# Second half of a batched diagonal softmax: exponentials of most columns computed before the last rows arrive, then rescaled at the end

A Trainium2 kernel in Tile, reviewed for correctness before it was run.

## The reference

~~~python
import numpy as np
def setup_inputs():
    B, N, D = 8, 4096, 512
    return {
        "x": np.random.randn(B, N, D).astype(np.float32),
        "y": np.random.randn(B, N, D).astype(np.float32),
    }
def reference(x, y):
    gram = np.matmul(x, y.transpose(0, 2, 1))
    diag = np.diagonal(gram, axis1=1, axis2=2)
    diag = diag - diag.max(axis=-1, keepdims=True)
    exp = np.exp(diag)
    return (exp / exp.sum(axis=-1, keepdims=True)).astype(np.float32)
import numpy as _np_drawn
_drawn = setup_inputs
def setup_inputs():
    _np_drawn.random.seed(257031952)
    return _drawn()
~~~

## The kernel before

This version passed the check below.

~~~python
from contextlib import ExitStack
import concourse.bass as bass
import concourse.tile as tile
from concourse import bass_utils, mybir
from concourse import bass_isa
from concourse._compat import with_exitstack
@with_exitstack
def kernel_body(
    ctx: ExitStack,
    tc: tile.TileContext,
    x: bass.AP,
    y: bass.AP,
    out: bass.AP,
):
    nc = tc.nc
    ctx.enter_context(tc.manual_schedule())
    f32 = mybir.dt.float32
    Alu = mybir.AluOpType
    Act = mybir.ActivationFunctionType
    X = mybir.AxisListType.X
    B, N, D = x.shape
    P = nc.NUM_PARTITIONS
    G = 32
    Q = P // G
    C = N // G
    R = 32
    H = R // 2
    K = 6
    W = 2
    F = H + 1
    L = 9
    E = 64
    V = 5 * D // 8
    U = D - V
    S = B // Q * (C // R)
    xv = x.rearrange("(s b) (j c) d -> s (b j) c d", b=Q, j=G)
    yv = y.rearrange("(s b) (j c) d -> s (b j) c d", b=Q, j=G)
    ov = out.rearrange("(s b) (j c) -> s (b j) c", b=Q, j=G)
    big = ctx.enter_context(tc.tile_pool(name="big", bufs=1))
    small = ctx.enter_context(tc.tile_pool(name="small", bufs=1))
    big.tile([P, E // 2], f32, name="lead")
    xflat = [big.tile([P, R * D + E], f32, name=f"xs{i}") for i in range(2)]
    yflat = big.tile([P, R * D + E], f32, name="ys")
    xs = [t[:, : R * D].rearrange("p (r d) -> p r d", d=D) for t in xflat]
    ys = yflat[:, : R * D].rearrange("p (r d) -> p r d", d=D)
    side = big.tile([P, K, D], f32, name="side")
    diag = [small.tile([P, C + 2 * i], f32, name=f"diag{i}") for i in range(B // Q)]
    res = [small.tile([P, C], f32, name=f"res{i}") for i in range(B // Q)]
    def columns(t, r0, n):
        c0 = t % (C // R) * R + r0
        return slice(c0, c0 + n)
    def rows(t, r0, n):
        return xs[t % 2][:, r0 : r0 + n, :]
    def dots_of(t, r0, n):
        return diag[t * R // C][:, columns(t, r0, n)]
    def load_x(t, r0, n):
        nc.sync.dma_start(out=rows(t, r0, n), in_=xv[t * R // C, :, columns(t, r0, n), :])
    def load_y(t, r0, n):
        nc.sync.dma_start(out=ys[:, r0 : r0 + n, :], in_=yv[t * R // C, :, columns(t, r0, n), :])
    def products(t, r0, n, yt):
        xt = rows(t, r0, n)
        nc.vector.tensor_tensor(out=xt, in0=xt, in1=yt, op=Alu.mult)
    def sums(t, r0, n):
        nc.vector.tensor_reduce(out=dots_of(t, r0, n), in_=rows(t, r0, n), axis=X, op=Alu.add)
    def sums_act(t, r0, n):
        for r in range(r0, r0 + n):
            row = xs[t % 2][:, r, :]
            nc.scalar.activation(out=row, in_=row, func=Act.Copy, accum_out=dots_of(t, r, 1))
    def dot(xt, yt, out):
        nc.vector.scalar_tensor_tensor(
            out=xt, in0=xt, scalar=1.0, in1=yt, op0=Alu.mult, op1=Alu.mult, accum_out=out
        )
    def dots(t, r0, n):
        for r in range(r0, r0 + n):
            dot(xs[t % 2][:, r, :], ys[:, r, :], dots_of(t, r, 1))
    def over_quadrant(name, column, op, negate=False):
        got = small.tile([P, 1], f32, name=name)
        nc.vector.tensor_reduce(
            out=got, in_=column.to_broadcast([P, G]), axis=X, op=op, negate=negate, apply_transpose=True
        )
        return got
    def largest(out, d):
        nc.vector.tensor_reduce(out=out, in_=d, axis=X, op=Alu.max)
    def exps(i, d):
        mxp = small.tile([P, 1], f32, name=f"mxp{i}")
        largest(mxp, d)
        nmx = over_quadrant(f"nmx{i}", mxp, Alu.max, negate=True)
        sump = small.tile([P, 1], f32, name=f"sump{i}")
        nc.scalar.activation(out=res[i], in_=diag[i][:, :C], func=Act.Exp, bias=nmx, scale=1.0, accum_out=sump)
        return sump
    def normalize(i, sump):
        total = over_quadrant(f"sum{i}", sump, Alu.add)
        rc = small.tile([P, 1], f32, name=f"rc{i}")
        nc.vector.reciprocal(out=rc, in_=total)
        nc.vector.tensor_single_scalar(out=res[i], in_=res[i], scalar=rc, op=Alu.mult)
    nc.scalar.preload_act_table(Act.Exp)
    nc.vector.addr_align(128, offset=0, max_nops=0)
    nc.scalar.addr_align(128, offset=0, max_nops=0)
    nc.vector.memset(yflat[:, R * D : R * D + 1], 1.0)
    nc.sync.drain()
    nc.sync.drain()
    for t in range(S - 2):
        load_x(t, 0, R)
        load_y(t, 0, R)
        nc.scalar.activation(out=side, in_=ys[:, R - K :, :], func=Act.Copy)
        if t == C // R:
            normalize(0, sump)
        products(t, 0, R - K, ys[:, : R - K, :])
        products(t, R - K, K, side)
        sums(t, 0, R - W)
        sums_act(t, R - W, W)
        if t == C // R - 1:
            sump = exps(0, diag[0])
    t = S - 2
    load_x(t, 0, R)
    load_y(t, 0, R)
    spare = rows(t + 1, R - L, L)
    nc.scalar.activation(out=spare, in_=ys[:, F - L : F, :], func=Act.Copy)
    products(t, 0, F - L, ys[:, : F - L, :])
    products(t, F - L, L, spare)
    products(t, F, R - F, ys[:, F:, :])
    sums(t, R - W, W)
    sums_act(t, 0, R - W)
    largest(diag[1][:, C + 1 :], diag[1][:, : C - 2 * R])
    t += 1
    chained = xflat[t % 2][:, R * D : R * D + 1]
    late = R * D - V
    upto = {load_x: 0, load_y: 0}
    done = 0
    for load, n in (
        (load_x, H - 1), (load_y, F), (load_x, 8), (load_y, 9), (load_x, 6), (load_y, 3), (load_y, 1)
    ):
        load(t, upto[load], n)
        upto[load] += n
        both = min(upto.values())
        dots(t, done, both - done)
        done = both
        if done == F:
            largest(diag[1][:, C : C + 1], diag[1][:, C - 2 * R : C - R + H])
    first = (R - 3) * D
    xt = xflat[t % 2]
    xrow = xv[t * R // C].rearrange("p c d -> p (c d)")
    end = ((t % (C // R)) + 1) * R * D
    nc.sync.dma_start(out=xt[:, first : late], in_=xrow[:, end - R * D + first : end - V])
    dots(t, done, 1)
    load_y(t, R - 2, 1)
    dots(t, R - 2, 1)
    load_y(t, R - 1, 1)
    dot(xt[:, late - U : late], yflat[:, late - U : late], chained)
    nc.sync.dma_start(out=xt[:, late : R * D], in_=xrow[:, end - V : end])
    dot(xt[:, late : R * D + 1], yflat[:, late : R * D + 1], dots_of(t, R - 1, 1))
    met = small.tile([P, C - R], f32, name="met")
    nc.scalar.activation(out=met, in_=diag[1][:, : C - R], func=Act.Copy)
    for p, n in ((0, H), (H, H), (2 * H, H), (3 * H, H), (4 * H, 2 * H), (6 * H, 2 * H)):
        nc.sync.dma_start(out=ov[0, p : p + n, :], in_=res[0][p : p + n, :])
    normalize(1, exps(1, diag[1][:, C - R + H :]))
    nc.scalar.dma_start(out=ov[1], in_=res[1])
_INS = ['x', 'y']
_OUTS = [((8, 4096), 'float32')]
def kernel(**inputs):
    import numpy as _np
    import concourse.bacc as _bacc
    import concourse.tile as _tile
    from concourse import mybir as _mybir
    from concourse.bass_utils import run_bass_kernel_spmd as _run
    nc = _bacc.Bacc("TRN2", target_bir_lowering=False, num_devices=1)
    arrays, args = {}, []
    for name in _INS:
        a = _np.ascontiguousarray(inputs[name])
        if a.dtype.kind in "iu":
            a = a.astype(_np.int64)
        arrays[f"in_{name}_dram"] = a
        args.append(nc.dram_tensor(f"in_{name}_dram", a.shape, _mybir.dt.from_np(a.dtype), kind="ExternalInput").ap())
    for i, (shape, dtype) in enumerate(_OUTS):
        dt = _mybir.dt.from_np(_np.dtype(dtype))
        args.append(nc.dram_tensor(f"out_{i}_dram", shape, dt, kind="ExternalOutput").ap())
    with _tile.TileContext(nc) as tc:
        kernel_body(tc, *args)
    r = _run(nc, [arrays], core_ids=[0])
    got = tuple(r.results[0][f"out_{i}_dram"] for i in range(len(_OUTS)))
    return got[0]
~~~

## The change

The change shortens the tail after the last load for the second group of four batches. Once the first 112 columns of dot products are known, their quadrant maximum is kept as an extra column of `diag[1]`, and their exponentials and partial sum are computed while the remaining rows stream in. At the end one small exponential over the last 16 columns plus the kept maximum yields both the late weights and the correction factor for the early ones. A weighted sum then gives the denominator, and the final scaling is split between VectorE and ScalarE. Five rows of the last tile also move from fused dots on VectorE to a product followed by a ScalarE sum.

~~~diff
--- before.py
+++ after.py
@@ -31,8 +31,10 @@
     L = 9
     E = 64
     V = 5 * D // 8
     U = D - V
+    M = 5
+    Z = C - R + H
     S = B // Q * (C // R)
     xv = x.rearrange("(s b) (j c) d -> s (b j) c d", b=Q, j=G)
     yv = y.rearrange("(s b) (j c) d -> s (b j) c d", b=Q, j=G)
     ov = out.rearrange("(s b) (j c) -> s (b j) c", b=Q, j=G)
@@ -43,10 +45,11 @@
     yflat = big.tile([P, R * D + E], f32, name="ys")
     xs = [t[:, : R * D].rearrange("p (r d) -> p r d", d=D) for t in xflat]
     ys = yflat[:, : R * D].rearrange("p (r d) -> p r d", d=D)
     side = big.tile([P, K, D], f32, name="side")
-    diag = [small.tile([P, C + 2 * i], f32, name=f"diag{i}") for i in range(B // Q)]
-    res = [small.tile([P, C], f32, name=f"res{i}") for i in range(B // Q)]
+    diag = [small.tile([P, C + i], f32, name=f"diag{i}") for i in range(B // Q)]
+    res = [small.tile([P, C + i], f32, name=f"res{i}") for i in range(B // Q)]
+    weights = small.tile([P, C - Z + 1], f32, name="weights")
     def columns(t, r0, n):
         c0 = t % (C // R) * R + r0
         return slice(c0, c0 + n)
     def rows(t, r0, n):
@@ -72,32 +75,57 @@
         )
     def dots(t, r0, n):
         for r in range(r0, r0 + n):
             dot(xs[t % 2][:, r, :], ys[:, r, :], dots_of(t, r, 1))
-    def over_quadrant(name, column, op, negate=False):
-        got = small.tile([P, 1], f32, name=name)
+    def over_quadrant(name, column, op, negate=False, got=None):
+        if got is None:
+            got = small.tile([P, 1], f32, name=name)
         nc.vector.tensor_reduce(
             out=got, in_=column.to_broadcast([P, G]), axis=X, op=op, negate=negate, apply_transpose=True
         )
         return got
     def largest(out, d):
         nc.vector.tensor_reduce(out=out, in_=d, axis=X, op=Alu.max)
-    def exps(i, d):
-        mxp = small.tile([P, 1], f32, name=f"mxp{i}")
+    def exp(i, cols, bias, accum=None):
+        nc.scalar.activation(
+            out=res[i][:, cols], in_=diag[i][:, cols], func=Act.Exp, bias=bias, scale=1.0, accum_out=accum
+        )
+    def maximum(i, d, got=None):
+        mxp = small.tile([P, 1], f32, name=f"mxp{i}{d.shape[1]}")
         largest(mxp, d)
-        nmx = over_quadrant(f"nmx{i}", mxp, Alu.max, negate=True)
-        sump = small.tile([P, 1], f32, name=f"sump{i}")
-        nc.scalar.activation(out=res[i], in_=diag[i][:, :C], func=Act.Exp, bias=nmx, scale=1.0, accum_out=sump)
-        return sump
-    def normalize(i, sump):
+        return over_quadrant(f"mx{i}{d.shape[1]}", mxp, Alu.max, negate=got is None, got=got)
+    def inverse(i, sump):
         total = over_quadrant(f"sum{i}", sump, Alu.add)
         rc = small.tile([P, 1], f32, name=f"rc{i}")
         nc.vector.reciprocal(out=rc, in_=total)
+        return rc
+    def normalize(i, sump):
+        rc = inverse(i, sump)
         nc.vector.tensor_single_scalar(out=res[i], in_=res[i], scalar=rc, op=Alu.mult)
+    def exps_early(i):
+        level = diag[i][:, C : C + 1]
+        maximum(i, diag[i][:, :Z], got=level)
+        nmx = small.tile([P, 1], f32, name="nmx_early")
+        nc.scalar.activation(out=nmx, in_=level, func=Act.Copy, scale=-1.0)
+        exp(i, slice(0, Z), nmx, weights[:, C - Z : C - Z + 1])
+    def finish(i):
+        late = slice(Z, C + 1)
+        exp(i, late, maximum(i, diag[i][:, late]))
+        sump = small.tile([P, 1], f32, name="sump_late")
+        parts = small.tile([P, C - Z + 1], f32, name="parts")
+        nc.vector.scalar_tensor_tensor(
+            out=parts, in0=res[i][:, late], scalar=1.0, in1=weights, op0=Alu.mult, op1=Alu.mult, accum_out=sump
+        )
+        rc = inverse(i, sump)
+        nc.vector.tensor_scalar(
+            out=res[i][:, :Z], in0=res[i][:, :Z], scalar1=res[i][:, C : C + 1], scalar2=rc, op0=Alu.mult, op1=Alu.mult
+        )
+        nc.scalar.activation(out=res[i][:, Z:C], in_=res[i][:, Z:C], func=Act.Copy, scale=rc)
     nc.scalar.preload_act_table(Act.Exp)
     nc.vector.addr_align(128, offset=0, max_nops=0)
     nc.scalar.addr_align(128, offset=0, max_nops=0)
     nc.vector.memset(yflat[:, R * D : R * D + 1], 1.0)
+    nc.vector.memset(weights[:, : C - Z], 1.0)
     nc.sync.drain()
     nc.sync.drain()
     for t in range(S - 2):
         load_x(t, 0, R)
@@ -109,9 +137,10 @@
         products(t, R - K, K, side)
         sums(t, 0, R - W)
         sums_act(t, R - W, W)
         if t == C // R - 1:
-            sump = exps(0, diag[0])
+            sump = small.tile([P, 1], f32, name="sump0")
+            exp(0, slice(0, C), maximum(0, diag[0]), sump)
     t = S - 2
     load_x(t, 0, R)
     load_y(t, 0, R)
     spare = rows(t + 1, R - L, L)
@@ -120,9 +149,8 @@
     products(t, F - L, L, spare)
     products(t, F, R - F, ys[:, F:, :])
     sums(t, R - W, W)
     sums_act(t, 0, R - W)
-    largest(diag[1][:, C + 1 :], diag[1][:, : C - 2 * R])
     t += 1
     chained = xflat[t % 2][:, R * D : R * D + 1]
     late = R * D - V
     upto = {load_x: 0, load_y: 0}
@@ -132,12 +160,16 @@
     ):
         load(t, upto[load], n)
         upto[load] += n
         both = min(upto.values())
+        if both and not done:
+            products(t, 0, M, ys[:, :M, :])
+            sums_act(t, 0, M)
+            done = M
         dots(t, done, both - done)
         done = both
         if done == F:
-            largest(diag[1][:, C : C + 1], diag[1][:, C - 2 * R : C - R + H])
+            exps_early(1)
     first = (R - 3) * D
     xt = xflat[t % 2]
     xrow = xv[t * R // C].rearrange("p c d -> p (c d)")
     end = ((t % (C // R)) + 1) * R * D
@@ -148,14 +180,12 @@
     load_y(t, R - 1, 1)
     dot(xt[:, late - U : late], yflat[:, late - U : late], chained)
     nc.sync.dma_start(out=xt[:, late : R * D], in_=xrow[:, end - V : end])
     dot(xt[:, late : R * D + 1], yflat[:, late : R * D + 1], dots_of(t, R - 1, 1))
-    met = small.tile([P, C - R], f32, name="met")
-    nc.scalar.activation(out=met, in_=diag[1][:, : C - R], func=Act.Copy)
     for p, n in ((0, H), (H, H), (2 * H, H), (3 * H, H), (4 * H, 2 * H), (6 * H, 2 * H)):
         nc.sync.dma_start(out=ov[0, p : p + n, :], in_=res[0][p : p + n, :])
-    normalize(1, exps(1, diag[1][:, C - R + H :]))
-    nc.scalar.dma_start(out=ov[1], in_=res[1])
+    finish(1)
+    nc.scalar.dma_start(out=ov[1], in_=res[1][:, :C])
 _INS = ['x', 'y']
 _OUTS = [((8, 4096), 'float32')]
 def kernel(**inputs):
     import numpy as _np
~~~

## The check

The check is the build for the chip, then a run in the instruction-level simulator with its race detector on. The run must end, and the outputs must be finite and agree with the reference within bounds. The ways it can end:

A. it passes
B. a data race: two accesses to the same memory (SBUF, PSUM or DRAM) that nothing orders, a PSUM bank conflict among them
C. a semaphore race: a wait that different increments can meet, or an increment or clear that is not ordered with a wait and can change what the wait sees
D. deadlock or hang: instructions wait on each other for ever, whether the build finds the cycle, the simulator stops, or the run times out
E. NaN or inf turns up in an output or on the way
F. wrong values: finite, but they differ from the reference by more than the check allows
G. a read of memory that was never written or still holds another tile's data, or an access out of bounds
H. the build refuses the kernel: no space, an operand or instruction that the hardware rules do not allow, or a check of the builder such as low-precision accumulation
I. the chip stops the program with an error

## The review, before the run

Constants: C=128, R=32, H=16, F=17, M=5, Z=112, S=8. `diag[1]` and `res[1]` have 129 columns; `weights` and `parts` have 17.

**Last-tile loop, trip by trip.** (x, y) loaded goes (15,0), (15,17), (23,17), (23,26), (29,26), (29,29), (29,30). On the second trip `if both and not done` fires once: products and ScalarE sums for rows 0–4, then `dots(t, 5, 10)`. The third trip does rows 15–16 and `done == F` fires once. Later trips cover rows 17–28, and rows 29–31 follow the loop as before. Every row is summed exactly once.

**Early columns complete.** `maximum(i, diag[i][:, :Z], got=level)` reads columns 0–111. Columns 0–95 come from t=4..6, and 96–111 are rows 0–15 of t=7, all issued earlier. Some were written by ScalarE (`sums_act`), so VectorE waits on ScalarE. Those sums need only products earlier in VectorE's order, so there is no cycle.

**`level`.** With `got` given, `negate` is False, so column 128 holds the positive quadrant maximum. `nmx_early` is its negative through `Act.Copy, scale=-1.0`. ScalarE applies scale before the function, so the sign is right. Later dots write columns 113–127, disjoint from the early exponential's reads of 0–111 and from column 128.

**`weights`.** The memset fills columns 0–15. The early exponential's `accum_out` fills column 16, `weights[:, C - Z : C - Z + 1]`. All 17 are written before the weighted sum. The old `sump` was also fresh, so `accum_out` overwrites and needs no seed.

**`finish`.** `late` covers 112–128, so its maximum includes `level`; the quadrant reduce returns the negated global maximum. `res[1][:, 128]` becomes exp(level − max), at most 1. The weighted sum is late terms plus factor × early sum, which is the right denominator. Columns 0–111 are multiplied by factor and `rc`; 112–127 by `rc`. Nothing overflows, and if the early maximum is global the factor is exp(0).

**Ordering at the end.** VectorE writes `res[1][:, :112]` while reading column 128; ScalarE writes 112–127. These are disjoint. The ScalarE-issued output DMA reads both parts, and the framework gives it dependencies on both writers. Removing `met` removes no needed order: it was a dead copy, and the late exponential reads only VectorE-written columns.

**Buffers used again.** `spare` (`xs[1]` rows 23–31) is reloaded only after its product. Rows 0–4 are multiplied in place and then summed by ScalarE; nothing reloads them. `chained` sits past the row data and is untouched.

**Names and slots.** Tile names are `mxp0128`, `mxp1112`, `mxp117`, `mx0128` and `mx117`; none collide in a one-buffer pool. The local `late` in `finish` shadows the outer integer harmlessly.

**Space.** The big pool takes 209,792 bytes per partition. The Trainium skill's SBUF page gives about 208 KiB (212,992) usable. With 32-byte padding the small pool goes from 2,784 to 2,688 bytes, so the total is 212,480 and fits. The wider `res[1]` and the extra small tiles are paid for by dropping `met`.

**Operand rules.** The two pointer scalars of `tensor_scalar` are both fp32; the skill's VectorE page requires that the two have the same dtype. `Copy` with `scale=rc` uses a per-partition pointer scale, which the skill's ScalarE page allows; bias stays immediate. All compute operands start at partition 0. Copy and Exp need no new table mix, since both were already used. `accum_out=None` is taken to be the default.

**Least trust.** Two places: the tight SBUF total, which depends on padding, and `nc.scalar.activation(out=res[i][:, Z:C], ..., func=Act.Copy, scale=rc)`, the first pointer scale on Copy in this kernel.

A 88%, B 2%, C 1%, D 1%, E 1%, F 2%, G 1%, H 4%, I 0%

Forecast: A

## The result

The version passed the check. It also gave the right result on a Trainium2 chip.

## Why

The build accepted the kernel, the simulator ran it with the race detector on, and the outputs agreed. A Trainium2 chip also gave the right result. No run with a part left out is shown, so the reasons below come from the code. All the slips named are not run.

**The split softmax.** The early part uses a level m1, the quadrant maximum of columns 0–111. It stores exp(d − m1) in `res[1]` and the partial sum in `weights` column 16. Because `got` is given, `negate=got is None` is False and column 128 of `diag[1]` holds +m1. The slice `late = slice(Z, C + 1)` includes that column, so the second maximum m covers all values, and column 128 of `res[1]` becomes exp(m1 − m). Multiplying the early terms by it gives exp(d − m). The 32 partitions of a quadrant hold one batch and all get the same m1 and m, so the partial sums can be added across them. Storing −m1 in column 128 would have spoiled both m and the factor.

**The weighted sum.** Its inputs are columns 112–128 and `weights`. The ones come from `nc.vector.memset(weights[:, : C - Z], 1.0)`, and the last column from the early exponential's accumulator. The product goes to a separate tile, `parts`. Writing it over `res[1][:, late]` would have replaced the factor in column 128 before `scalar1=res[i][:, C : C + 1]` read it.

**Completeness of the early columns.** On the second trip of the load loop `both` is 15. Rows 0–4 go through `products` and `sums_act`, and `done = M` makes the next call `dots(t, 5, 10)`. The third trip adds rows 15 and 16, so columns 0–112 exist when `done == F` starts `exps_early(1)`, which needs 0–111. Without `done = M`, `dots` would have begun at row 0 and multiplied five already multiplied rows by y again.

**Order between engines.** The early maximum on VectorE waits for ScalarE's sums of rows 0–4. Those sums, and the ScalarE work queued before them, wait on VectorE only for instructions issued earlier there, so these waits do not form a cycle. Later dots write columns 113–127, apart from what the early exponential reads. At the end VectorE scales columns 0–111 and ScalarE 112–127. The output DMA follows both in code order and reads what both wrote, and the framework makes it wait for them.

**Order within ScalarE.** `nmx_early` is written by a Copy, and the exponential issued next on the same engine reads it as its bias. No wait is written in the kernel; it relies on the framework to put one there. The detector found nothing and the values were right.

**Space.** By hand the tiles come to 209,792 + 2,688 = 212,480 bytes per partition, a few hundred below the about 208 KiB counted as usable. The build confirms that they fit, not the exact margin.

**Not settled.** The late columns hold 512 of each batch's 4,096 values. If none of batches 4–7 has its maximum there, the factor is exp(0) in all four. With independent random values that chance is about (7/8)^4, or 0.59. The run therefore may not have tested a factor below 1; that case rests on the algebra. The result also does not say whether the tail became shorter.

## On a chip

A simulator pass alone leaves open whether ScalarE's Exp and its Copy with `scale=rc` give close enough values on the chip, and whether the generated waits hold under real timing. Here a chip run gave the right result; how many runs were made, and with which inputs, is not shown. This rests on the code and the reported result, not on a skill page.

## The review in hindsight

The forecast was right. Two steps decided it. The trip count, "(15,0), (15,17), (23,17), (23,26), (29,26), (29,29), (29,30)", showed that rows 0–4 are summed once and that columns 0–111 exist when the early maximum runs. The checks of `level` and `finish`, with "late terms plus factor × early sum, which is the right denominator", settled the sign and the rescaling. The two places named for least trust, the SBUF total and the Copy with a pointer scale, were both accepted by the build.

The main gap is about order. The review checked the sign of `nmx_early` but not what orders its write before its read. The Copy that writes it and the exponential that reads it as a bias are consecutive ScalarE instructions, so this was a new dependence within one engine and deserved a line. Likewise, "All 17 are written before the weighted sum" names no order between ScalarE's accumulator write and VectorE's read; the framework's dependence on `weights` supplies it. It also did not ask whether the test inputs would ever make the correction factor differ from 1.

## What to carry to other kernels

When a softmax is split into an early and a late part, check that the kept maximum has the right sign and enters the final maximum, and that the factor made from it scales both the early terms and the early sum. Check that the factor survives in its column until its last reader. Then count the rows trip by trip to see that the early part is complete when it is used, and ask whether the test data gives a factor other than 1.
